# A change to a kernel

A Trainium2 kernel in Tile. Each change is traced through the code before it is run; then its result is given, and at the end why.

## The inputs

From the reference program:

~~~python
D_MODEL = 1024
BATCH = 1
SEQ = 1024
DEPTH = 2
GRID_W = 64
CTX_LEN = 256
HEAD = 64
D_RWKV = D_MODEL // 2
H_RWKV = D_RWKV // HEAD
D_CONV = D_MODEL // 4
D_FOUR = D_MODEL - D_RWKV - D_CONV
FOUR_GROUP = 64
G_FOUR = D_FOUR // FOUR_GROUP
LORA_W = 64
LORA_A = 64
LORA_G = 128
D_RWKV_IN = 3 * D_RWKV + 2 * LORA_W + 2 * LORA_A + LORA_G
RWKV_SPLITS = (D_RWKV, 2 * D_RWKV, 3 * D_RWKV, 3 * D_RWKV + LORA_W, 3 * D_RWKV + 2 * LORA_W,
               3 * D_RWKV + 2 * LORA_W + LORA_A, 3 * D_RWKV + 2 * LORA_W + 2 * LORA_A)
D_IN = D_RWKV_IN + 3 * D_CONV + D_FOUR
CONV_W = 3
N_GROUPS = 4
EXPERTS_PER_GROUP = 8
N_EXPERTS = N_GROUPS * EXPERTS_PER_GROUP
TOP_K = 2
D_EXPERT = D_MODEL // 2
MOE_BLOCK = 128
RMS_EPS = 1e-6
GN_EPS = 64e-5
kernel_name = "hybrid_rwkv7_shortconv_fourier_hmoe_dit"
_drawn_inputs = setup_inputs
def setup_inputs(seed: int = 0) -> dict:
    key = jax.random.key(seed)
    k = jax.random.split(key, 32)
    f32 = jnp.float32
    L, D = DEPTH, D_MODEL
    def nrm(i, shape, s):
        return jax.random.normal(k[i], shape, f32) * s
    return {
        "x": nrm(0, (BATCH, SEQ, D), 1.0),
        "c": nrm(1, (BATCH, D), 1.0),
        "ctx": nrm(2, (BATCH, CTX_LEN, D), 1.0),
        "c_ctx": nrm(3, (D,), 1.0),
        "ada_w": nrm(4, (L, D, 6 * D), 0.5 * D ** -0.5),
        "ada_b": nrm(5, (L, 6 * D), 0.02),
        "norm1_g": 1.0 + nrm(6, (L, D), 0.05),
        "norm2_g": 1.0 + nrm(7, (L, D), 0.05),
        "w_in": nrm(8, (L, D, D_IN), D ** -0.5),
        "mu_shift": jax.random.uniform(k[9], (L, D_RWKV_IN), f32),
        "decay_w0": jax.random.uniform(k[10], (L, 2, D_RWKV), f32, -6.0, -1.0),
        "decay_w2": nrm(11, (L, 2, LORA_W, D_RWKV), 0.5 * LORA_W ** -0.5),
        "iclr_a0": nrm(12, (L, 2, D_RWKV), 0.1),
        "iclr_a2": nrm(13, (L, 2, LORA_A, D_RWKV), 0.5 * LORA_A ** -0.5),
        "gate_g2": nrm(14, (L, LORA_G, D_RWKV), LORA_G ** -0.5),
        "k_k": 0.85 + nrm(15, (L, D_RWKV), 0.05),
        "k_a": 1.0 + nrm(16, (L, D_RWKV), 0.05),
        "r_k": nrm(17, (L, H_RWKV, HEAD), 0.1),
        "gn_w": 1.0 + nrm(18, (L, D_RWKV), 0.05),
        "gn_b": nrm(19, (L, D_RWKV), 0.02),
        "conv_w": nrm(20, (L, CONV_W, D_CONV), 0.5),
        "conv_gain": 1.0 + nrm(21, (L, D_CONV), 0.05),
        "four_gain": 1.0 + nrm(22, (L, D_FOUR), 0.05),
        "w_out": nrm(23, (L, D, D), D ** -0.5),
        "router_g_w": nrm(24, (L, D, N_GROUPS), D ** -0.5),
        "router_g_b": nrm(25, (L, N_GROUPS), 0.01),
        "router_e_w": nrm(26, (L, D, N_EXPERTS), D ** -0.5),
        "router_e_b": nrm(27, (L, N_EXPERTS), 0.01),
        "exp_gate": nrm(28, (L, N_EXPERTS, D, D_EXPERT), D ** -0.5),
        "exp_up": nrm(29, (L, N_EXPERTS, D, D_EXPERT), D ** -0.5),
        "exp_down": nrm(30, (L, N_EXPERTS, D_EXPERT, D), D_EXPERT ** -0.5),
        "final_g": 1.0 + nrm(31, (D,), 0.05),
    }
def setup_inputs(seed=0):
    import zlib
    import numpy as np
    out = dict(_drawn_inputs(seed))
    spreads = {}
    factors = {'decay_w2': 4.782,
     'iclr_a0': 5.141,
     'k_a': 2.698,
     'gn_w': 4.719,
     'gn_b': 7.865,
     'conv_gain': 3.537,
     'four_gain': 3.595,
     'router_g_b': 20.278,
     'router_e_b': 21.201,
     'norm2_g': 2.686}
    for name, (base, spread) in spreads.items():
        noise = np.random.default_rng([zlib.crc32(name.encode()), seed]).standard_normal(out[name].shape)
        drawn = base * np.exp(spread * noise) if base else spread * noise
        out[name] = __import__('jax').numpy.asarray(drawn.astype(out[name].dtype))
    for name, factor in factors.items():
        out[name] = (out[name] * factor).astype(out[name].dtype)
    return out
~~~

## The kernel

This version passes the check below. Parts that the changes do not touch are left out, as marked.

~~~python
# ... lines 1 to 6 stand in the diff
from concourse import mybir
F32 = mybir.dt.float32
F32R = mybir.dt.float32r
I32 = mybir.dt.int32
U32 = mybir.dt.uint32
AF = mybir.ActivationFunctionType
OP = mybir.AluOpType
AX = mybir.AxisListType
PSUM = bass.MemoryType.PSUM
DRAM = bass.MemoryType.DRAM
P = 128
D = 1024
L = 1024
LC = 256
T = L + LC
NT = T // P
KD = D // P
# ... lines 24 to 26 left out
NE = 32
FE = 512
C = 64
# ... lines 30 to 41 left out
NL, NH, NW, N2, NS = 14, 16, 9, 2, 14
HT, HC = T // 2, NCH // 2
# ... lines 44 to 47 left out
for _n, _w in (("g1", 8), ("mu", 15), ("w0", 8), ("a0", 8), ("kk", 4), ("ka", 4), ("rk", 4), ("gnw", 4),
# ... lines 49 to 51 left out
NV = _o
class Pace:
# ... lines 54 to 57 left out
    def go(self):
        if self.cost == self.HOLD:
            self.left = 0.0
            self.one(nullcontext())
    def start(self, stream):
        self.stream = stream
        self.cost = next(stream)
    def point(self, mm, weight):
        self.points.append((mm.ins, weight))
    def defer(self, n, fn):
        self.later.append([n, fn])
    def after(self):
        return self.tc.issue_after(self.last)
    def one(self, ctx):
# ... lines 72 to 78 left out
        while self.later and not self.open and (self.cost is None or self.later[0][0] <= 0):
            self.later.pop(0)[1]()
    def feed(self, n):
        points, self.points = self.points, []
        total = sum(w for _, w in points)
        for ins, w in points:
            self.left += w * n / total
            first = True
            while self.cost is not None and self.left > self.cost / 2:
                self.left -= self.cost
                self.one(self.tc.issue_after(ins) if first else nullcontext())
                first = False
    def free(self, n=1e9, until=None):
        while self.cost is not None and n > 0 and not (until and until()):
            n -= self.cost
            self.one(nullcontext())
class K:
    def __init__(self, tc, a):
        self.tc, self.nc, self.a = tc, tc.nc, a
    def vec(self, n, i=0, w=None):
# ... lines 99 to 105 stand in the diff
        return self.sb.tile(shape, dt, name="wk", bufs=NW)
    def st(self, shape, dt):
        self.nst = (self.nst + 1) % NS
# ... lines 109 to 114 stand in the diff
        (eng or nc.vector).tensor_tensor(lo, src, hi.bitcast(F32), op=OP.subtract)
    def consts(self, pool):
        nc, a = self.nc, self.a
        self.ident = pool.tile([P, P], F32, name="ident")
        nc.sync.dma_start(self.ident, a["ident"])
        self.res = pool.tile([P, 6], F32, name="res")
        nc.sync.dma_start(self.res, a["resmask"])
        self.ones = pool.tile([P, P], F32, name="ones")
# ... lines 123 to 131 left out
        self.io = pool.tile([P, P], F32, name="io")
        nc.sync.dma_start(self.io, a["iota"])
# ... lines 134 to 136 left out
        self.tid = pool.tile([P, 2, NT], F32, name="tid")
        nc.sync.dma_start(self.tid[:, 0], a["tokid"])
        nc.vector.tensor_scalar(self.tid[:, 1], self.tid[:, 0], float(T + 1), None, op0=OP.add)
        nc.vector.tensor_scalar(self.tid[:, 0], self.tid[:, 0], 1.0, None, op0=OP.add)
        self.iob = pool.tile([P, 8], F32, name="iob")
        nc.vector.tensor_scalar(self.iob, self.io[:, 0:8], -1000.0, None, op0=OP.add)
        self.cc = pool.tile([P, KD, 2], F32, name="cc")
        cr = pool.tile([P, KD, 2], F32, name="cr")
# ... lines 145 to 147 left out
    def ada(self, cols, wt, bt, ps, dst=None):
        nc, a = self.nc, self.a
        st = {}
        part = [slice(32 * q, 32 * q + 2) for q in range(2 * len(cols))]
        half = [(l, slice(c0 + q * 512, c0 + (q + 1) * 512)) for l, c0 in cols for q in range(2)]
        def loads(k):
            ws = []
            for l, c0 in cols:
                ws.append(wt())
                nc.sync.dma_start(ws[-1], a["ada_w"][l, k * P:(k + 1) * P, c0:c0 + 1024])
            if k == KD - 1:
# ... lines 159 to 161 left out
            return ws
        def work(k, ws):
            if k == 0:
                st["ps"] = ps()
            for q, p in enumerate(part):
                nc.tensor.matmul(st["ps"][p, :], self.cc[:, k, :], ws[q // 2][:, q % 2 * 512:q % 2 * 512 + 512],
                                 start=(k == 0), stop=(k == KD - 1))
            if k < KD - 1:
                return
            b = st["b"]
            for q, (p, (l, cs)) in enumerate(zip(part, half)):
                nc.vector.tensor_tensor(b[p, :], st["ps"][p, :], b[p, :], op=OP.add)
                if dst is None:
                    nc.sync.dma_start(self.mod[l][:, cs], b[p, :])
                    continue
                pt = ps()
                for j in range(4):
                    nc.tensor.matmul(pt[:, 2 * j:2 * j + 2], b[p, j * P:(j + 1) * P], self.ident[p, p], start=True,
                                     stop=True)
                nc.vector.tensor_copy(dst[:, 4 * q:4 * q + 4].rearrange("p q s -> p (q s)"), pt[:, :8])
        return [(lambda k=k: loads(k), lambda ws, k=k: work(k, ws)) for k in range(KD)]
    def norm_tile(self, xt, sp, n=D):
# ... lines 184 to 192 left out
    def begin(self, l):
        tc, nc = self.tc, self.nc
        self.hp = tc.alloc_tile_pool(name="hp", bufs=1, reuse_waits="tile")
        self.hh = self.hp.tile([P, KD, T], F32R, name="hh")
        self.hl_ = self.hp.tile([P, KD, T], F32R, name="hl")
        self.n1 = tc.alloc_tile_pool(name="n1", bufs=2, reuse_waits="tile")
        self.n1p = tc.alloc_tile_pool(name="n1p", bufs=2, space=PSUM, reuse_waits="tile")
        self.am = self.n1.tile([P, 8, 2], F32, name="am", bufs=1)
        self.vt = self.vts[l]
        self.pre = {}
    def begun(self):
        self.n1p.release()
        self.n1.release()
    def weights(self, l, j):
        hp = self.hp
        wr = hp.tile([P, KD, P], F32, name="wr")
        self.nc.sync.dma_start(wr, self.a["w_in"][l, j])
        wh = hp.tile([P, KD, P], F32R, name="wh", bufs=2)
        wl = hp.tile([P, KD, P], F32R, name="wl", bufs=2)
        self.split(wh, wl, wr)
# ... lines 213 to 218 left out
    def norm1(self, t0, xs):
        nc = self.nc
        n, w = len(xs), 1 if t0 < 2 else 0
        for k in range(KD):
            ps = self.n1p.tile([P, 512], F32, name="n1ps", bufs=4)
            for i, xn in enumerate(xs):
                nc.tensor.transpose(ps[:, i * P:(i + 1) * P], xn[:, k * P:(k + 1) * P], self.ident)
            hf = self.n1.tile([P, 512], F32, name="hf", bufs=3)
# ... lines 227 to 232 left out
            sl = slice(t0 * P, (t0 + n) * P)
            self.split(self.hh[:, k, sl], self.hl_[:, k, sl], hf[:, :n * P], nc.gpsimd if k % 4 == 3 else None)
    def start(self, x):
        nc, tc = self.nc, self.tc
        self.begin(0)
        wp = tc.alloc_tile_pool(name="ad", bufs=2, side="right", reuse_waits="tile")
        pp = tc.alloc_tile_pool(name="adp", bufs=1, space=PSUM, reuse_waits="tile")
        w_a = lambda: wp.tile([P, 1024], F32, name="w", bufs=10)
        p_a = lambda: pp.tile([P, 512], F32, name="ps", bufs=2)
        b_a = lambda: wp.tile([P, 512], F32, name="b", bufs=2)
        mc = self.ada([(0, 0), (0, D)], w_a, b_a, p_a, self.mc)
        xs = []
        for t in range(NT):
            xt = wp.tile([P, D], F32, name="xt", bufs=NT)
# ... lines 247 to 249 left out
            xs.append(xt)
# ... lines 251 to 256 left out
        for t0, n in ((0, 2), (2, 4), (6, 4)):
            self.norm1(t0, xs[t0:t0 + n])
        for p in (pp, wp):
            p.release()
        self.begun()
    def inproj(self, l, last):
        nc, tc, a = self.nc, self.tc, self.a
        t0_, ns = (2, 1) if last else (0, 2)
        tl = slice(t0_ * P, T)
        hh, hl = self.hh, self.hl_
        sp = tc.alloc_tile_pool(name="ip", bufs=1, reuse_waits="tile")
        un = tc.alloc_tile_pool(name="un", bufs=1, side="right", reuse_waits="tile")
        pp = tc.alloc_tile_pool(name="ipp", bufs=1, space=PSUM, reuse_waits="tile")
        qp = tc.alloc_tile_pool(name="ipq", bufs=1, space=PSUM, reuse_waits="tile")
        up = tc.alloc_tile_pool(name="unp", bufs=1, space=PSUM, side="right", reuse_waits="tile")
# ... lines 272 to 290 left out
        bk_ = [up, 2]
        def bank():
            return bk_[0].tile([P, 1024], F32, name="ps1", bufs=bk_[1])
        def project(j, use, ctx=True):
            wh, wl = self.pre.pop(j) if j in self.pre else self.weights(l, j)
# ... lines 296 to 317 left out
        def between():
# ... lines 319 to 321 left out
            if loaded:
                work, ws = loaded.pop(0)
# ... lines 324 to 333 left out
        def shifted(j, name, bufs=1, ctx=True):
# ... lines 335 to 352 left out
        def norms(p, k):
            sq = sp.tile([P, T], F32, name="v")
            nc.scalar.activation(sq, k, AF.Square, scale=self.vec("kk", p))
            def late():
                ps = qp.tile([P, 512], F32, name="pl")
# ... lines 358 to 368 left out
        def heads(p, hf, k, inv):
            kk = un.tile([P, HT], F32, name="kk", bufs=2)
# ... lines 371 to 375 left out
            nc.vector.scalar_tensor_tensor(kk, k[:, hf * HT:(hf + 1) * HT], self.vec("kk", p), ps[:, :HT],
                                           op0=OP.mult, op1=OP.mult)
# ... lines 378 to 380 left out
        def gates(p, hf, d, lw, la):
            t0 = hf * HT
# ... lines 383 to 401 left out
        def factors(p, hf, d, r, k, kk, g, kds):
# ... lines 403 to 413 left out
            lo, hi = slice(0, 64), slice(64, 128)
# ... lines 415 to 468 left out
        def inverse(u0, n, eng, new=None):
# ... lines 470 to 484 left out
            def finish():
                if new is None:
                    xt = un.tile([P, 32, 32], F32, name="zt")[:n]
                    nc.scalar.activation(xt, gt.rearrange("q i a -> q a i"), AF.Copy)
                    nc.sync.dma_start(self.diag(self.gD, j0, n), gt)
                else:
                    xs = [qp.tile([P, 512], F32, name=name)[:n].rearrange("q (a i) -> q a i", i=32)
                          for name in ("pq", "pl")]
                    for x, sl in zip(xs, (slice(0, 16), slice(16, 32))):
                        nc.scalar.activation(x, gt[:, :, sl].rearrange("q i a -> q a i"), AF.Copy)
                    nc.sync.dma_start(self.diag(self.gD, j0, n), gt)
                    xt = gt
                    for x, sl in zip(xs, (slice(0, 16), slice(16, 32))):
                        nc.scalar.activation(xt[:, sl], x, AF.Copy)
                nc.sync.dma_start(self.diag(self.xD, j0, n), xt)
            return finish
        def merge(u, new, bank="pq"):
# ... lines 502 to 505 left out
            ro = [(slice(64 * e, 64 * e + 32), slice(64 * e + 32, 64 * e + 64)) for e in range(2)]
            lo, hi = slice(0, 32), slice(32, 64)
# ... lines 508 to 531 left out
        def values(p):
            zo = yield from shifted(8 + p, "v")
            nc.sync.dma_start(self.vT[p], zo)
            def late():
                for t0 in range(0, NT, 4):
                    n = min(4, NT - t0)
                    ps = qp.tile([P, 512], F32, name="pl").rearrange("q (t e d) -> q t e d", e=2, d=C)
# ... lines 539 to 639 left out
        def stream():
# ... lines 641 to 654 left out
            cs_.append(sp.tile([P, T], F32, name="zs"))
# ... lines 656 to 672 left out
        for u, (p, hf, d) in enumerate(units):
# ... lines 674 to 680 left out
            if u % 2 == 0:
                kk, kds = heads(p, hf, rks[p][1], invs[p]), []
# ... lines 683 to 703 left out
        def beside():
# ... lines 705 to 716 left out
            bk_[:] = [tc.alloc_tile_pool(name="ips", bufs=1, space=PSUM, reuse_waits="tile"), 1]
# ... lines 718 to 724 left out
    def fourier2(self, last, sp, pp):
# ... lines 726 to 728 left out
        def first():
# ... lines 730 to 740 left out
        def finish(ps_u, v, m, n=2):
            d = sp.tile([P, 2, 256], F32, name="fd", bufs=2)
            if v is None:
                nc.scalar.activation(d[:m, :n].rearrange("q s c -> q (s c)"), ps_u, AF.Copy)
            else:
                nc.scalar.activation(d[:m, 1], ps_u, AF.Copy)
                nc.vector.tensor_tensor(d[:m, 0], d[:m, 1], v, op=OP.subtract)
                nc.vector.tensor_tensor(d[:m, 1], d[:m, 1], v, op=OP.add)
            sq = sp.tile([P, 256], F32, name="RH", bufs=2)
            ss = sp.tile([P, 2], F32, name="mean", bufs=2)
            for i in range(n):
                nc.scalar.activation(sq[:m], d[:m, i], AF.Square, accum_out=ss[:m, i:i + 1])
            r = sp.tile([P, 2], F32, name="var", bufs=2)
            nc.scalar.activation(r[:m, :n], ss[:m, :n], AF.Sqrt, bias=self.eps[:m, 0:1], scale=1.0 / 256)
            nc.vector.reciprocal(r[:m, :n], r[:m, :n])
            for i in range(n):
                nc.scalar.activation(d[:m, i], d[:m, i], AF.Copy, scale=r[:m, i:i + 1])
            return d
        def middle(_):
            alt, altr, xe = st["alt"], st["altr"], st["xe"]
            ps = pp.tile([P, 2, 256], F32, name="pl")
# ... lines 762 to 766 left out
            ps = pp.tile([P, 2, 256], F32, name="pm")
# ... lines 768 to 774 left out
        SEGS = ((LC, L, (0, 1, 2, 3), "dft_l"), (0, LC, (4,), "dft_c"))
# ... lines 776 to 780 left out
        def rows(s, lt, dt):
            s0, N, tiles, _ = SEGS[s]
            n = len(tiles)
            xe, altr, mid = st["xe"], st["altr"], st["mid"]
            ps = pp.tile([P, 2, 256], F32, name="pl")
# ... lines 786 to 795 left out
            pt = pp.tile([P, 2, 2, P], F32, name="pm")
# ... lines 797 to 800 left out
            lo = 1 if lt == 0 else 0
# ... lines 802 to 809 left out
            t0 = s0 + lt * P
# ... lines 811 to 833 left out
        return bass.AP(tensor=t.tensor, offset=t.offset + m * U_, ap=[[C, C], [U_, n], [1, C]])
    @staticmethod
    def diag(t, b, n):
        return bass.AP(tensor=t.tensor, offset=t.offset + b * Q, ap=[[Q, n], [C, 32], [1, 32]])
    def scan(self, l, last):
        nc, a = self.nc, self.a
        sp, pp = self.sc, self.scp
# ... lines 841 to 848 left out
        def load(d, n):
            hg = seq[d][n]
            ld = self.st
            RLs[d, n] = []
            for e in range(2):
                RL = ld([P, 2, 4, 2, C], F32)
                src = self.rlD[d][e].rearrange("(h s n) q p x -> h n q s (p x)", h=2, s=2)[hg // 5, hg % 5]
                nc.sync.dma_start(RL.rearrange("q s p c t -> q s (p c t)"), src)
                RLs[d, n].append(RL)
            values(d, n)
            AB = ld([P, 2, 4, 2, C], F32)
            nc.sync.dma_start(AB.rearrange("q s p c t -> q (s p c t)"), self.abD[d][hg].rearrange("q s p x -> q (s p x)"))
            ABs[d, n] = AB
            BT = ld([P, 2, 4, 2, C], F32)
            dma = nc.sync.dma_start(BT.rearrange("q c p e d -> q c (p e d)"),
                              self.btD[d][2 * hg:2 * hg + 2].rearrange("c q p x -> q c (p x)"))
            BTs[d, n] = BT
            self.last_load = dma.ins
        def order(d):
            return (1, 0) if d else (0, 1)
        def values(d, n):
            VS = self.st([P, 2, 2, 4, C], F32)
            VSs[d, n] = VS
            t0 = 2 * seq[d][n] * C
# ... lines 873 to 875 left out
        def step(d, n, i):
# ... lines 877 to 881 left out
            RS = pp.tile([P, 2, 4, C], F32, name="pR", bufs=2)
            YU = pp.tile([P, 2, 4, C], F32, name="pU", bufs=2)
# ... lines 884 to 903 left out
            nxt = (n, order(d)[1]) if i == 0 else (n + 1, order(d)[0]) if n < 9 else None
# ... lines 905 to 945 left out
    def reader(self, l):
        nc, a = self.nc, self.a
        sp, pp = self.sp, self.scp
# ... lines 949 to 1006 left out
    def weights_out(self, l):
        self.wo = []
        for k in range(KD):
            wr = self.ld([P, D], F32)
            self.nc.sync.dma_start(wr, self.a["w_out"][l, k * P:(k + 1) * P, :])
            wk = [self.hl([P, D], F32R) for _ in range(2)]
# ... lines 1013 to 1018 left out
    def outproj(self, l, last, xin, xmid, hx, readout, ots, route):
        nc, a = self.nc, self.a
        sp, pp = self.sp, self.pp
# ... lines 1022 to 1043 left out
        def transposed(src, k4, hT):
            pt = self.scp.tile([P, 4, P], F32, name="pU", bufs=2)
            for k in range(4):
                kk = k4 * 4 + k
                nc.tensor.transpose(pt[:, k, :], src[:, kk * P:(kk + 1) * P], self.ident)
            nc.scalar.activation(hT[:, k4 * 4:k4 * 4 + 4], pt, AF.Copy)
        def routing(hT):
            pr = pp.tile([P, 36], F32, name="pm")
            for k in range(KD):
                nc.tensor.matmul(pr, hT[:, k, :], rw[:, k, :], start=(k == 0), stop=(k == KD - 1))
            return pr
        def offset(md):
            hT = self.wk([P, KD, P], F32)
            for k4 in range(2):
                transposed(md[1], k4, hT)
            md[3] = sp.tile([P, 36], F32, name="lb", bufs=2)
            nc.vector.tensor_tensor(md[3], routing(hT), rb, op=OP.add)
        def project(t, ot, md, i, pair, near, at):
            tk = slice(t * P, (t + 1) * P)
            oo = [self.wk([P, KD, P], F32R) for _ in range(2)]
            self.split(oo[0], oo[1], ot, nc.gpsimd)
            xt = self.ld([P, D], F32)
            nc.sync.dma_start(xt, xin[tk, :])
            m = self.wk([P, D], F32)
            hT = self.wk([P, KD, P], F32)
            for n in range(2):
                fs = slice(n * 512, (n + 1) * 512)
                ps = pp.tile([P, 512], F32, name="pA", bufs=2)
                for k in range(KD):
                    for q, (o, w_) in enumerate(((0, 0), (0, 1), (1, 0))):
                        nc.tensor.matmul(ps, oo[o][:, k, :], w[k][w_][:, fs], start=(k == 0 and q == 0),
                                         stop=(k == KD - 1 and q == 2))
# ... lines 1076 to 1080 left out
                jobs.append([at[n], lambda n=n: transposed(m, n, hT)])
            nc.sync.dma_start(xmid[tk, :], xt)
            sq = h = self.ld([P, D], F32)
# ... lines 1084 to 1086 left out
            nc.scalar.activation(r, ss, AF.Sqrt, bias=self.eps[:, 0:1], scale=1.0 / D)
# ... lines 1088 to 1090 left out
            def logits():
# ... lines 1092 to 1094 left out
                if i == 1:
                    rt = route(pair, self.lgt)
                    next(rt)
                    jobs.append([R_AT[near][0], lambda: next(rt)])
                    jobs.append([R_AT[near][1], lambda: next(rt, None)])
            jobs.append([at[2], logits])
        pairs = self.pairs(last)
        w_a = lambda: self.xg()
        p_a = lambda: pp.tile([P, 512], F32, name="pl")
        adas = [] if last else self.ada([(l + 1, 0), (l + 1, D)], w_a, lambda: w_a()[:, :512], p_a, self.mc)
        md = None
        for j, pair in enumerate(pairs):
            if j == 0 or pairs[j - 1] == (0, 1):
                md = [*modulation(1 if pair == (0, 1) else 0), None]
                jobs.append([3, lambda md=md: offset(md)])
            for i, t in enumerate(pair):
# ... lines 1111 to 1116 left out
                project(t, ots.pop(t), md, i, pair, j == len(pairs) - 2, T_AT[i + 1 if pair == pairs[-1] else 0])
        while jobs:
            point()
    NOV = 18
    def router(self, last, R):
        nc, a = self.nc, self.a
        sp, pp = self.sp, self.pp
        V = nc.vector
        NOV = self.NOV
        def tl(shape, name, dt=F32, bufs=1):
            return self.sb.tile([P] + shape, dt, name="rt_" + name, bufs=bufs)
# ... lines 1128 to 1131 left out
        io, tri, iob = self.io, self.tri, self.iob
# ... lines 1133 to 1135 left out
        def onehot(vals, w, pre):
# ... lines 1137 to 1139 left out
            V.tensor_tensor(eq, vals, bc(mx, w), op=OP.is_equal)
# ... lines 1141 to 1144 left out
            V.tensor_tensor(eq, ib, bc(mn, w), op=OP.is_equal)
            return mx, eq
        def route(pair, lg):
# ... lines 1148 to 1163 left out
            for c, oh in enumerate((oh1, oh2)):
# ... lines 1165 to 1169 left out
            yield
            rk = pp.tile([P, n, 32], F32, name="pm")
# ... lines 1172 to 1179 left out
            rb_ = []
            for c in range(2):
                for i in range(n):
                    ro = tl([P], "ro", bufs=4)
                    V.tensor_scalar(ro, io, r[:, c, i], None, op0=OP.is_equal)
                    bo = tl([32], "bo", bufs=4)
                    V.tensor_scalar(bo, M[:, c, i], self.tid[:, c, pair[i]:pair[i] + 1], None, op0=OP.mult)
                    rb_.append((ro, bo))
            yield
            pid = pp.tile([P, 32], F32, name="pm")
            for i, (ro, bo) in enumerate(rb_):
                nc.tensor.matmul(pid, ro, bo, start=(i == 0), stop=(i == 3))
            V.tensor_tensor(ids, ids, pid, op=OP.add)
# ... lines 1193 to 1200 left out
            for i, t in enumerate(pair):
                V.tensor_copy(R["gate"][:, t, 0:1], den[:, i])
                V.tensor_tensor(R["gate"][:, t, 1:2], den[:, i], ed[:, i], op=OP.mult)
            for c in range(2):
                t2 = tl([n, 32], "t2", bufs=2)
                V.tensor_tensor(t2, M[:, c], io[:, None, 0:32].to_broadcast([P, n, 32]), op=OP.mult)
                e = tl([n, 1], "e", bufs=2)
                V.tensor_reduce(e, t2, AX.X, OP.add)
                for i, t in enumerate(pair):
                    V.tensor_copy(ea[:, c, t], e[:, i])
                    V.tensor_copy(ra[:, c, t], r[:, c, i])
        def rows(dst_g, dst_s, val, w):
            z = tl([w], "z")
            V.tensor_scalar(z, val, 0.0, 1e6, op0=OP.is_equal, op1=OP.mult)
            s = tl([w], "s")
            V.tensor_scalar(s, val, float(T), float(-T), op0=OP.is_gt, op1=OP.mult)
            V.scalar_tensor_tensor(z, z, -1.0, val, op0=OP.add, op1=OP.add)
            V.tensor_tensor(dst_g, z, s, op=OP.add)
            V.tensor_copy(dst_s, z)
        def primary():
            rows(R["gat"][:, 0:NE], R["sca"][:, 0:NE], ids, 32)
# ... lines 1222 to 1229 stand in the diff
            V.tensor_scalar(thr, io[:, 1:10], 128.0, None, op0=OP.mult)
            c9 = tl([32, 9], "c9")
            V.tensor_tensor(c9, cnt[:, :, None].to_broadcast([P, 32, 9]), thr[:, None, :].to_broadcast([P, 32, 9]),
                            op=OP.is_gt)
            ov = tl([32], "ov")
            V.tensor_reduce(ov, c9, AX.X, OP.add)
            oe = tl([32], "oe")
            on = tl([32], "on")
            V.memset(on, 1.0)
            V.tensor_tensor_scan(oe, on, ov, 0.0, op0=OP.mult, op1=OP.add)
            os_ = tl([32], "os")
            V.tensor_tensor(os_, oe, ov, op=OP.subtract)
            V.tensor_copy(R["nov"], oe[0:1, 31:32])
            xq = tl([NOV, 32], "xq")
            V.tensor_tensor(xq, oe[:, None, :].to_broadcast([P, NOV, 32]),
                            io[:, 0:NOV, None].to_broadcast([P, NOV, 32]), op=OP.is_le)
            xs = tl([NOV], "xs")
# ... lines 1247 to 1253 stand in the diff
                V.tensor_tensor(b9, r.to_broadcast([P, m, 9]), thr[:, None, :].to_broadcast([P, m, 9]), op=OP.is_ge)
                b = tl([m, 1], "b")
                V.tensor_reduce(b, b9, AX.X, OP.add)
                eq = tl([m, 32], "eq")
                V.tensor_tensor(eq, e.to_broadcast([P, m, 32]), io[:, None, 0:32].to_broadcast([P, m, 32]), op=OP.is_equal)
                V.tensor_tensor(eq, eq, os_[:, None, :].to_broadcast([P, m, 32]), op=OP.mult)
                o = tl([m, 1], "o")
                V.tensor_reduce(o, eq, AX.X, OP.add)
                V.tensor_tensor(o, o, b, op=OP.add)
# ... lines 1263 to 1277 stand in the diff
        nc, tc, a = self.nc, self.tc, self.a
        sp, pp = self.sp, self.pp
# ... lines 1280 to 1325 stand in the diff
                    for i, (xi, wi) in enumerate(PASS):
                        nc.tensor.matmul(o, x.xT[xi][:, kk, :], w[wi][:, k, :], start=(kk == 0 and i == 0),
                                         stop=(kk == KD - 1 and i == 2))
        def act(x):
            x.s = self.sb.tile([P, 512], F32, name="s2", bufs=N2)
# ... lines 1331 to 1374 stand in the diff
            ex = nc.values_load(R["ovx"][0:1, bass.ds(i, 1)], min_val=0, max_val=NE - 1)
            ix = []
            for n in ("gat", "sca"):
                idx = sp.tile([P, 1], I32, name="idx" + n, bufs=1)
# ... lines 1379 to 1391 stand in the diff
        self.nc.sync.dma_start(xt, xmid[t * P:(t + 1) * P, :])
        return xt
    def combine(self, l, last, xmid, yb, R, xout, xts):
        nc, a = self.nc, self.a
        sp, sb = self.n1, self.sb
        rw_ = {}
        if not last:
            self.scales()
        def row(src):
            r = self.xg()
            nc.sync.dma_start(r, src[None, :].to_broadcast([P, D]))
            return r
        fg = row(a["final_g"]) if last else None
        xs, t0 = [], 2 if last else 0
        for t in range(2 if last else 0, NT):
            w = 1 if t < 2 else 0
            if w not in rw_:
                rw_[w] = row(self.mod[l][w, 5 * D:6 * D])
# ... lines 1410 to 1412 left out
            tk = slice(t * P, (t + 1) * P)
            xt = xts.pop(0) if xts else self.residual(xmid, t)
            y0 = sp.tile([P, D], F32, name="y0", bufs=5)
            nc.sync.dma_start(y0, yb[t * P:(t + 1) * P, :])
            y1 = sp.tile([P, D], F32, name="y1", bufs=3)
            nc.sync.dma_start(y1, yb[T + t * P:T + (t + 1) * P, :])
            nc.scalar.activation(y0, y0, AF.Copy, scale=R["gate"][:, t, 0:1])
# ... lines 1420 to 1425 left out
            nc.scalar.activation(r, ss, AF.Sqrt, bias=self.eps[:, 0:1], scale=1.0 / D)
            nc.vector.reciprocal(r, r)
            if last:
                nc.vector.scalar_tensor_tensor(xt, xt, r, fg, op0=OP.mult, op1=OP.mult)
                nc.sync.dma_start(xout[(t - 2) * P:(t - 1) * P, :], xt)
                continue
            nc.sync.dma_start(xout[tk, :], xt)
            nc.vector.tensor_scalar(y0, xt, r, None, op0=OP.mult)
            xs.append(y0)
            if t % 2:
                self.norm1(t0, xs)
                t0, xs = t + 1, []
def dft(n, scale):
    k = np.arange(n)
    ang = 2 * np.pi * ((k[:, None] * k[None, :]) % n) / n
    return (np.cos(ang) * scale), (np.sin(ang) * scale)
def host(inputs):
    f = lambda v: np.ascontiguousarray(np.asarray(v), dtype=np.float32)
    I = {k: np.asarray(v) for k, v in inputs.items()}
    A = {}
    A['x0'] = f(np.concatenate([I['ctx'][0], I['x'][0]], 0))
    A['cc'] = f(np.stack([I['c'][0], I['c_ctx']], -1).reshape(8, 128, 2).transpose(1, 0, 2))
    A['ada_w'] = f(I['ada_w']); A['ada_b'] = f(I['ada_b'])
    A['w_in'] = f(I['w_in'].reshape(2, 8, 128, 23, 128).transpose(0, 3, 2, 1, 4))
    cols = []
    def col(v):
        cols.append(v.reshape(2, -1, 128).transpose(0, 2, 1))
    col(I['norm1_g']); col(I['mu_shift']); col(I['decay_w0'].reshape(2, -1)); col(I['iclr_a0'].reshape(2, -1))
    col(I['k_k']); col(I['k_a']); col(I['r_k'].reshape(2, -1)); col(I['gn_w']); col(I['gn_b'])
    col(I['conv_w'].reshape(2, -1)); col(I['conv_gain']); col(I['four_gain']); col(I['norm2_g'])
    col(I['ada_b'])
    A['vecs'] = f(np.concatenate(cols, -1))
    p = np.arange(128)
    rm = np.zeros((128, 6), np.float32)
    for j in range(4): rm[:, j] = p % 4 == j
    for j in range(2): rm[:, 4 + j] = p % 2 == j
    A['resmask'] = rm
    A['ident'] = np.eye(128, dtype=np.float32)
    c, s = dft(64, 1.0)
    z = np.zeros((64, 64))
    A['dft_ch'] = f(np.concatenate([np.block([[c, z], [z, c]]), np.block([[s, z], [z, s]])], 1))
    for n, nm in ((1024, 'dft_l'), (256, 'dft_c')):
        c, s = dft(n, 1 / np.sqrt(n * 64))
        m = np.stack([c, s])[:, :n // 2, :n // 2]
        k = n // 256
        A[nm] = f(m.reshape(2, k, 128, k, 128).transpose(3, 2, 0, 1, 4))
    alt = (1.0 - 2.0 * (np.arange(128) % 2))[:, None] / np.sqrt(np.array([1024.0, 256.0]) * 64)[None, :]
    A['alt_c'] = f(alt)
    A['alt_r'] = f(alt.T[None])
    return A
def host2(A, inputs):
    f = lambda v: np.ascontiguousarray(np.asarray(v), dtype=np.float32)
    I = {k: np.asarray(v) for k, v in inputs.items()}
    A['decay_w2'] = f(I['decay_w2'].reshape(2, 128, 512)); A['iclr_a2'] = f(I['iclr_a2'].reshape(2, 128, 512)); A['gate_g2'] = f(I['gate_g2'])
    i = np.arange(64)
    s, t = i[:, None], i[None, :]
    m = np.zeros((128, 2, 2, 128), np.float32)
    ab = -1.0 * (s < t)
    for d in range(2):
        if d == 0: rb, ak, rk = s <= t, s < t, s <= t
        else: rb, ak, rk = s + t <= 63, s + t > 63, s >= t
        m[0:64, d, 0] = np.concatenate([ab, rb], 1); m[64:, d, 0] = np.concatenate([ak, rk], 1)
        m[0:64, d, 1] = np.concatenate([ak, rk], 1); m[64:, d, 1] = np.concatenate([ab, rb], 1)
    A['amask'] = m
    return A
def host3(A, inputs):
    f = lambda v: np.ascontiguousarray(np.asarray(v), dtype=np.float32)
    I = {k: np.asarray(v) for k, v in inputs.items()}
    A['w_out'] = f(I['w_out'])
    rw = np.concatenate([I['router_g_w'], I['router_e_w']], -1)
    A['router_w'] = f(rw.reshape(2, 8, 128, 36).transpose(0, 2, 1, 3))
    A['router_b'] = f(np.concatenate([I['router_g_b'], I['router_e_b']], -1))
    A['norm2_g'] = f(I['norm2_g']); A['final_g'] = f(I['final_g'])
    A['iota'] = f(np.broadcast_to(np.arange(128), (128, 128)))
# ... lines 1500 to 1506 stand in the diff
    k = K(tc, a)
    dp = tc.alloc_tile_pool(name="scratch", bufs=1, space=DRAM)
    def dram(name, shape):
        return dp.tile(shape, F32, name=name)
    k.mod = [dram(f"mod{l}", [2, 6 * D]) for l in range(DEPTH)]
    k.rlD = [[dram(f"rlD{d}{e}", [NCH, P, 4, 2 * C]) for e in range(2)] for d in range(2)]
    k.abD = [dram(f"abD{d}", [NCH // 2, P, 2, 4, 2 * C]) for d in range(2)]
# ... lines 1514 to 1518 left out
    k.oT = dram("oT", [KD, P, T])
# ... lines 1520 to 1524 left out
    xs = [a["x0"], dram("x1", [T, D])]
    xmid, hx = dram("xmid", [T, D]), dram("hx", [T, D])
    yb = dram("yb", [2 * T, D])
    cp = tc.alloc_tile_pool(name="const", bufs=1)
    k.consts(cp)
    vts = []
    for l in range(DEPTH):
        vts.append(cp.tile([P, NV], F32, name=f"vt{l}"))
        nc.sync.dma_start(vts[l], a["vecs"][l])
    nb = NE + k.NOV
    k.vts = vts
    R = {"gate": cp.tile([P, NT, 2], F32, name="gate"), "gat": cp.tile([P, nb], I32, name="gat"),
         "sca": cp.tile([P, nb], I32, name="sca"), "nov": cp.tile([1, 1], I32, name="nov"),
         "ovx": cp.tile([1, k.NOV], I32, name="ovx")}
    k.start(xs[0])
    for l in range(DEPTH):
        last = l == DEPTH - 1
        beside = k.inproj(l, last)
        k.sc = tc.alloc_tile_pool(name="sc", bufs=2, side="right", reuse_waits="tile")
        k.scp = tc.alloc_tile_pool(name="scp", bufs=1, space=PSUM, side="right", reuse_waits="tile")
        fill = None
        for step, _ in enumerate(k.scan(l, last)):
            if fill is None:
# ... lines 1548 to 1553 stand in the diff
                wout, ots, early, begun = k.weights_out(l), {}, [], step
            b = step - begun
            if F_AT[0] * b // F_AT[1] > F_AT[0] * (b - 1) // F_AT[1]:
                next(fill, None)
            next(wout, None)
            if step >= E_AT[0]:
                if not early:
                    early = [(t, readout(t, True)) for t in k.pairs(last)[0]]
                    plan = [0, 1] + [None] * E_AT[1] + [0, 1]
                if plan:
                    i = plan.pop(0)
                    if i is not None:
                        with tc.issue_after(k.last_load):
                            next(early[i][1])
        assert fill is not None
        for g in (fill, wout):
            for _ in g:
                pass
        for t, g in early or [(t, readout(t)) for t in k.pairs(last)[0]]:
            ots[t] = k.whole(g)
        k.sc.release()
        k.sb = tc.alloc_tile_pool(name="v", bufs=2, side="right", reuse_waits="tile")
        route, primary, finish = k.router(last, R)
# ... lines 1577 to 1585 stand in the diff
        else:
            k.begin(l + 1)
        k.combine(l, last, xmid, yb, R, out if last else xs[1], xts)
        if last:
            k.n1.release()
        else:
            k.begun()
        k.sb.release()
    cp.release()
    dp.release()
def kernel(**inputs):
    from concourse.bass_utils import run_bass_kernel_spmd
    A = host3(host2(host(inputs), inputs), inputs)
    nc = bacc.Bacc("TRN2", target_bir_lowering=False, num_devices=1)
    arrays, args = {}, {}
    for n, v in A.items():
        arrays[f"in_{n}"] = v
        args[n] = nc.dram_tensor(f"in_{n}", v.shape, mybir.dt.from_np(v.dtype), kind="ExternalInput").ap()
    out = nc.dram_tensor("out_y", (L, D), F32, kind="ExternalOutput").ap()
# ... lines 1605 to 1607 left out
    return np.asarray(r.results[0]["out_y"]).reshape(1, L, D)
~~~

## The check

Each version is built for the chip and then run in the instruction-level simulator with its race detector on. The run must end, and the outputs must be finite and agree with the reference within bounds. A version can fail by a data race, a semaphore race, a deadlock, NaN or inf, wrong values, a read of memory that it has not written, or a refusal by the build. The simulator fills memory that was never written with NaN and refuses most reads of bytes that still belong to an earlier tile. Tile gives a tile its slot at its first write; tiles of one tag take their slots in the order in which the code first writes them, while other ready work may be reordered; a deadlock over slots is found when the kernel is built.

## Change 1, to the kernel above

~~~diff
--- before.py
+++ after.py
@@ -1,6 +1,6 @@
 import math
 import numpy as np
-from contextlib import nullcontext
+from contextlib import contextmanager, nullcontext
 import concourse.bass as bass
 import concourse.tile as tile
 import concourse.bacc as bacc
@@ -99,7 +99,9 @@
         o, ww = VOFF[n]
         return self.vt[:, o + i:o + i + (w or 1)]
     def ld(self, shape, dt):
-        return self.sp.tile(shape, dt, name="ld", bufs=NL)
+        return self.lp.tile(shape, dt, name="ld", bufs=NL)
+    def ld2(self):
+        return self.lp.tile([P, 2 * D], F32, name="ld2", bufs=NL // 2)
     def hl(self, shape, dt):
         return self.sp.tile(shape, dt, name="hl", bufs=NH)
     def wk(self, shape, dt):
@@ -109,6 +111,23 @@
         return self.sc.tile(shape, dt, name=f"st{self.nst}", bufs=1)
     def xg(self):
         return self.sb.tile([P, D], F32, name="xg", bufs=3)
+    @contextmanager
+    def in_order(self):
+        tc = self.tc
+        cur = self.nc.cur_bb
+        traced = cur.bb.instructions
+        first = traced[-1]
+        yield
+        assert self.nc.cur_bb is cur
+        start = next(k for k in reversed(range(len(traced))) if traced[k] is first) + 1
+        before = {}
+        for i in traced[start:]:
+            if i.engine == mybir.EngineType.SP:
+                continue
+            if i.engine in before:
+                tc.add_manual_dep(i, before[i.engine], mybir.DependencyInfo(mybir.DependencyClass.NoSync,
+                                                                            mybir.DependencyReason.DATA), reason="in_order")
+            before[i.engine] = i.name
     def split(self, hi, lo, src, eng=None):
         nc = self.nc
         nc.scalar.activation(hi, src, AF.Copy)
@@ -1222,8 +1241,10 @@
         def finish():
             t0 = 2 if last else 0
             m = NT - t0
+            yield
             ct = pp.tile([P, 32], F32, name="pl")
             nc.tensor.matmul(ct, self.ones, S, start=True, stop=True)
+            yield
             cnt = tl([32], "cnt")
             V.tensor_copy(cnt, ct)
             thr = tl([9], "thr")
@@ -1247,7 +1268,10 @@
             V.tensor_reduce(xs, xq, AX.X, OP.add)
             V.tensor_scalar(xs, xs, 31.0, None, op0=OP.min)
             V.tensor_copy(R["ovx"], xs[0:1, :])
-            pid = pp.tile([P, NOV], F32, name="pl")
+            val = tl([NOV], "val")
+            V.memset(val, 0.0)
+            yield
+            yield
             for c in range(2):
                 r, e = ra[:, c, t0:], ea[:, c, t0:]
                 b9 = tl([m, 9], "b9")
@@ -1263,15 +1287,21 @@
                 V.tensor_tensor(o, o, b9[:, :, 0:1], op=OP.mult)
                 V.tensor_scalar(o, o, -1.0, None, op0=OP.add)
                 V.scalar_tensor_tensor(b, b, -128.0, r, op0=OP.mult, op1=OP.add)
-                for i in range(m):
-                    ro = tl([P], "ro", bufs=4)
-                    V.tensor_scalar(ro, io, b[:, i], None, op0=OP.is_equal)
-                    bo = tl([32], "bo", bufs=4)
-                    V.tensor_scalar(bo[:, :NOV], io[:, 0:NOV], o[:, i], self.tid[:, c, t0 + i:t0 + i + 1],
-                                    op0=OP.is_equal, op1=OP.mult)
-                    nc.tensor.matmul(pid, ro, bo[:, :NOV], start=(c == 0 and i == 0), stop=(c == 1 and i == m - 1))
-            val = tl([NOV], "val")
-            V.tensor_copy(val, pid)
+                for i0 in range(0, m, 2):
+                    rb_ = []
+                    for i in (i0, i0 + 1):
+                        ro = tl([P], "ro", bufs=4)
+                        V.tensor_scalar(ro, io, b[:, i], None, op0=OP.is_equal)
+                        bo = tl([32], "bo", bufs=4)
+                        V.tensor_scalar(bo[:, :NOV], io[:, 0:NOV], o[:, i], self.tid[:, c, t0 + i:t0 + i + 1],
+                                        op0=OP.is_equal, op1=OP.mult)
+                        rb_.append((ro, bo))
+                    yield
+                    pid = pp.tile([P, NOV], F32, name="pl")
+                    for i, (ro, bo) in enumerate(rb_):
+                        nc.tensor.matmul(pid, ro, bo[:, :NOV], start=i == 0, stop=i == 1)
+                    V.tensor_tensor(val, val, pid, op=OP.add)
+                    yield
             rows(R["gat"][:, NE:], R["sca"][:, NE:], val, NOV)
         return route, primary, finish
     def experts(self, l, hx, yb, R, finish, xmid, t0):
@@ -1280,46 +1310,42 @@
         xgs = [self.xg() for _ in range(3)]
         for xg in xgs:
             nc.gpsimd.memset(xg, 0.0)
-        PIECES = [("exp_gate", 2), ("exp_up", 2)] * 4 + [("exp_down", 1)] * 4
         class Expert:
             pass
-        def load(x):
-            e = x.e
-            for i, (name, kh) in enumerate(PIECES):
-                src = a[name][l, e] if isinstance(e, int) else a[name][l, bass.ds(e, 1)].rearrange("o d f -> (o d) f")
-                h = i // 2 if i < 8 else i - 8
-                w = self.ld([P, kh, src.shape[1]], F32)
-                nc.sync.dma_start(w, src.rearrange("(k q) f -> q k f", q=P)[:, h * kh:(h + 1) * kh, :])
-                x.ws.append(w)
-                yield
-        def expert(e, gat, sca, xg, nxt=None):
+        def expert(e, gat, sca, xg):
             x = Expert()
-            x.e, x.xg, x.sca, x.nxt, x.ws, x.head = e, xg, sca, nxt, [], False
-            x.load = load(x)
+            x.e, x.xg, x.sca, x.w, x.cut = e, xg, sca, {}, {}
             nc.gpsimd.indirect_dma_start(out=xg, out_offset=None, in_=hx,
                                          in_offset=bass.IndirectOffsetOnAxis(ap=gat, axis=0),
                                          bounds_check=T - 1, oob_is_err=False)
             return x
-        def cut(x, i):
-            w = x.ws[i]
-            hi, lo = (self.hl(list(w.shape), F32R) for _ in range(2))
-            self.split(hi, lo, w, nc.gpsimd if i in (3, 9) or x.head and i < 8 else None)
-            if x.nxt is not None:
-                next(x.nxt.load)
-            return hi, lo
-        def turn(x):
-            x.xT = [self.wk([P, KD, P], F32R) for _ in range(2)]
-            for k4 in range(2):
-                pt = pp.tile([P, 4, P], F32, name=("pm", "pl")[k4])
-                for k in range(4):
-                    kk = k4 * 4 + k
-                    nc.tensor.transpose(pt[:, k, :], x.xg[:, kk * P:(kk + 1) * P], self.ident)
-                self.split(x.xT[0][:, k4 * 4:k4 * 4 + 4], x.xT[1][:, k4 * 4:k4 * 4 + 4], pt)
-            x.g = self.scp.tile([P, 512], F32, name="pR", bufs=2)
-            x.u = self.scp.tile([P, 512], F32, name="pU", bufs=2)
+        def load(x, i):
+            e = x.e
+            name, h = ("exp_gu", i) if i < 4 else ("exp_dn", i - 4)
+            src = a[name][l, e, h] if isinstance(e, int) else a[name][l, bass.ds(e, 1), h].rearrange("o q f -> (o q) f")
+            w = self.ld2()
+            nc.sync.dma_start(w, src)
+            x.w[i] = w.rearrange("q (g k f) -> q g k f", g=2, k=2 if i < 4 else 1)
+        def cut(x, *pieces, pool=None):
+            for i in pieces:
+                w = x.w[i // 2][:, i % 2]
+                hi, lo = (self.hl(list(w.shape), F32R) for _ in range(2))
+                self.split(hi, lo, w, nc.gpsimd if i == pool else None)
+                x.cut[i] = hi, lo
+        def turn(x, k4):
+            if k4 == 0:
+                x.xT = [self.wk([P, KD, P], F32R) for _ in range(2)]
+            pt = pp.tile([P, 4, P], F32, name=("pl", "pm")[k4])
+            for k in range(4):
+                kk = k4 * 4 + k
+                nc.tensor.transpose(pt[:, k, :], x.xg[:, kk * P:(kk + 1) * P], self.ident)
+            self.split(x.xT[0][:, k4 * 4:k4 * 4 + 4], x.xT[1][:, k4 * 4:k4 * 4 + 4], pt)
         PASS = ((0, 0), (0, 1), (1, 0))
         def up(x, h):
-            gw, uw = cut(x, 2 * h), cut(x, 2 * h + 1)
+            if h == 0:
+                x.g = self.scp.tile([P, 512], F32, name="pR", bufs=2)
+                x.u = self.scp.tile([P, 512], F32, name="pU", bufs=2)
+            gw, uw = x.cut.pop(2 * h), x.cut.pop(2 * h + 1)
             for k in range(2):
                 kk = 2 * h + k
                 for o, w in ((x.g, gw), (x.u, uw)):
@@ -1331,44 +1357,97 @@
             nc.scalar.activation(x.s, x.g, AF.Sigmoid)
             nc.vector.tensor_tensor(x.s, x.s, x.g, op=OP.mult)
             nc.vector.tensor_tensor(x.s, x.s, x.u, op=OP.mult)
+        def turned(x):
+            pt = pp.tile([P, 4, P], F32, name="pm")
+            x.h = self.wk([P, 2, 4, P], F32R)
+            for f2 in (slice(0, 2), slice(2, 4)):
+                for f in range(f2.start, f2.stop):
+                    nc.tensor.transpose(pt[:, f, :], x.s[:, f * P:(f + 1) * P], self.ident)
+                self.split(x.h[:, 0, f2], x.h[:, 1, f2], pt[:, f2])
         def down(x):
-            pt = pp.tile([P, 4, P], F32, name="pm")
+            x.y = [pp.tile([P, 512], F32, name="pA", bufs=2) for _ in range(2)]
             for f in range(4):
-                nc.tensor.transpose(pt[:, f, :], x.s[:, f * P:(f + 1) * P], self.ident)
-            h = self.wk([P, 2, 4, P], F32R)
-            self.split(h[:, 0], h[:, 1], pt)
-            y = [pp.tile([P, 512], F32, name="pA", bufs=2) for _ in range(2)]
-            for f in range(4):
-                dw = cut(x, 8 + f)
+                dw = x.cut.pop(8 + f)
                 for i, (hi_, wi) in enumerate(PASS):
                     for n in range(2):
-                        nc.tensor.matmul(y[n], h[:, hi_, f, :], dw[wi][:, 0, n * 512:(n + 1) * 512],
+                        nc.tensor.matmul(x.y[n], x.h[:, hi_, f, :], dw[wi][:, 0, n * 512:(n + 1) * 512],
                                          start=(f == 0 and i == 0), stop=(f == 3 and i == 2))
+        def out(x):
             o = self.wk([P, D], F32)
             for n in range(2):
-                nc.scalar.activation(o[:, n * 512:(n + 1) * 512], y[n], AF.Copy)
+                nc.scalar.activation(o[:, n * 512:(n + 1) * 512], x.y[n], AF.Copy)
             nc.gpsimd.indirect_dma_start(out=yb, out_offset=bass.IndirectOffsetOnAxis(ap=x.sca, axis=0), in_=o,
                                          in_offset=None, bounds_check=2 * T - 1, oob_is_err=False)
         def slot(e):
             return expert(e, R["gat"][:, e:e + 1], R["sca"][:, e:e + 1], xgs[e % 3])
-        x = slot(0)
-        for _ in x.load:
-            pass
-        x.nxt, x.head = slot(1), True
-        turn(x)
-        up(x, 0)
+        order = [(0, i) for i in range(4)]
         for e in range(NE):
-            for h in range(1, 4):
-                up(x, h)
-            act(x)
-            if x.nxt is not None:
-                turn(x.nxt)
-                x.nxt.nxt = slot(e + 2) if e + 2 < NE else None
-                up(x.nxt, 0)
-            down(x)
-            x = x.nxt
-            if e == 2:
-                finish()
+            order += [(e + 1, 0)] * (e + 1 < NE) + [(e, 4), (e, 5)] + [(e + 1, i) for i in (1, 2, 3)] * (e + 1 < NE)
+        asked = iter(order)
+        xs = {}
+        def ask():
+            e, i = next(asked, (None, None))
+            if e is not None:
+                load(xs[e], i)
+        late = finish()
+        with self.in_order():
+            for e in range(3):
+                xs[e] = slot(e)
+            for _ in range(NL // 2):
+                ask()
+            x = xs[0]
+            for h in range(3):
+                cut(x, 2 * h, 2 * h + 1)
+                ask()
+            turn(x, 0)
+            turn(x, 1)
+            turn(xs[1], 0)
+            up(x, 0)
+            cut(x, 6, 7)
+            ask()
+            cut(xs[1], 0)
+            for e in range(NE):
+                x, n1, n2 = xs[e], xs.get(e + 1), xs.get(e + 2)
+                if e:
+                    out(xs.pop(e - 1))
+                if e + 3 < NE:
+                    xs[e + 3] = slot(e + 3)
+                if n1:
+                    cut(n1, 1)
+                    ask()
+                if e >= 2:
+                    next(late, None)
+                up(x, 1)
+                cut(x, 8)
+                if n1:
+                    turn(n1, 1)
+                cut(x, 9)
+                ask()
+                up(x, 2)
+                cut(x, 10, 11)
+                ask()
+                up(x, 3)
+                if e >= 2:
+                    next(late, None)
+                act(x)
+                if n1:
+                    up(n1, 0)
+                    cut(n1, 2, 3, pool=3)
+                    ask()
+                turned(x)
+                if n2:
+                    turn(n2, 0)
+                down(x)
+                if n1:
+                    cut(n1, 4, 5)
+                    ask()
+                    cut(n1, 6, 7)
+                    ask()
+                if n2:
+                    cut(n2, 0)
+            for _ in late:
+                pass
+            out(x)
         xts = [self.residual(xmid, t) for t in range(t0, t0 + 4)]
         nov = nc.values_load(R["nov"], min_val=0, max_val=self.NOV)
         with tc.For_i(0, nov, 1) as i:
@@ -1379,13 +1458,18 @@
                 nc.vector.tensor_copy(idx, R[n][:, bass.ds(i + NE, 1)])
                 ix.append(idx)
             x = expert(ex, ix[0], ix[1], xgs[0])
-            for _ in x.load:
-                pass
-            turn(x)
+            for i in range(6):
+                load(x, i)
+            turn(x, 0)
+            turn(x, 1)
             for h in range(4):
+                cut(x, 2 * h, 2 * h + 1)
                 up(x, h)
             act(x)
+            turned(x)
+            cut(x, 8, 9, 10, 11)
             down(x)
+            out(x)
         return xts
     def residual(self, xmid, t):
         xt = self.wk([P, D], F32)
@@ -1500,7 +1584,9 @@
     i = np.arange(128)
     A['tri'] = f(i[:, None] < i[None, :])
     A['tokid'] = f(np.arange(10)[None, :] * 128 + i[:, None])
-    for n in ('exp_gate', 'exp_up', 'exp_down'): A[n] = f(I[n])
+    gu = np.stack([I['exp_gate'], I['exp_up']], 2).reshape(2, 32, 2, 4, 2, 128, 512)
+    A['exp_gu'] = f(gu.transpose(0, 1, 3, 5, 2, 4, 6).reshape(2, 32, 4, 128, 2048))
+    A['exp_dn'] = f(I['exp_down'].reshape(2, 32, 2, 2, 128, 1024).transpose(0, 1, 2, 4, 3, 5).reshape(2, 32, 2, 128, 2048))
     return A
 def trace(tc, a, out):
     nc = tc.nc
@@ -1548,6 +1634,7 @@
                 if next(beside, True) is None:
                     continue
                 k.sp = tc.alloc_tile_pool(name="w", bufs=2, reuse_waits="tile")
+                k.lp = tc.alloc_tile_pool(name="ldp", bufs=1, reuse_waits="tile")
                 k.pp = tc.alloc_tile_pool(name="wp", bufs=1, space=PSUM, reuse_waits="tile")
                 readout = k.reader(l)
                 fill = k.fill(k.fourier2(last, k.sp, k.pp))
@@ -1577,9 +1664,12 @@
         with tc.issue_after(k.last_load):
             k.outproj(l, last, xs[l], xmid, hx, readout, ots, route)
         primary()
+        k.lp.release()
+        k.lp = tc.alloc_tile_pool(name="lde", bufs=1, reuse_waits="tile")
         xts = k.experts(l, hx, yb, R, finish, xmid, 2 if last else 0)
         k.scp.release()
         k.pp.release()
+        k.lp.release()
         k.sp.release()
         if last:
             k.n1 = tc.alloc_tile_pool(name="n1", bufs=2, reuse_waits="tile")
~~~

### Trace

1. Hunks in order.
- Import of `contextmanager`.
- `ld` moves from `self.sp` to `self.lp`; new tag `ld2`, `[P, 2048]` F32, `NL // 2` = 7 slots.
- New `in_order`: a manual NoSync edge from each non-SP instruction to the previous one of its engine.
- `finish` becomes a generator. Its `ct` and `pid` are PSUM tiles of tag `pl`; `pid` becomes one tile per two tokens, summed into `val`.
- Expert rewrite: `load`, `cut`, `turn`, `up`, `turned`, `down`, `out`. PSUM tags are `pl`, `pm`, `pR`, `pU`, `pA`; SBUF tags include `ld2`, `hl`, `wk`, `xg`.
- Main loop software-pipelined under `in_order`; the dynamic overflow loop is adapted.
- Host arrays `exp_gu` and `exp_dn` replace three.
- `lp` pools `ldp` and `lde` are allocated and released.

2. Host layout. `exp_gu`: `np.stack(..., 2)` gives (2,32,2,1024,512), reshaped to (2,32,g=2,h=4,k=2,q=128,f=512). Transpose (0,1,3,5,2,4,6) gives l,e,h,q,g,k,f. The view `"q (g k f) -> q g k f", g=2, k=2` agrees: piece 2h is gate, 2h+1 is up. `exp_dn`: 512 rows become (2,2,128), giving l,e,h,q,g,f; the view has k=1, and piece 8+f is load 4+f//2, half f%2. Row f*128+q matches `x.h[:, :, f]`. Closed.

3. SBUF space. `ld` had 14 × 4096 = 57344 bytes per partition; `ld2` has 7 × 8192 = 57344. `ldp` is released before `lde` is allocated, so they need not coexist. The new `val` was already a tag. Growth is small, so no total is needed.

4. Load slots. Do the seven `ld2` slots stall? The first seven asks are (0,0..3),(1,0),(0,4),(0,5). The eighth, (1,1), needs the slot of (0,0), whose readers are cuts 0 and 1, traced just before that ask. The next asks follow `cut(x,2,3)`, `cut(x,4,5)` and `cut(x,6,7)`. At e=0 `cut(n1, 1)` finishes (1,0) before the following ask, and cuts 8,9 and 10,11 free (0,4) and (0,5). SP is exempt from the ordering, and each reuse has an earlier-traced reader. Closed.

5. `hl` slots: 16 tiles are 8 pairs. The head cuts 0..5 (6 pairs), `up(x,0)` consumes two, then 6,7 and piece 0 of expert 1 make 7. At e=0 piece 1 makes 8; `up(x,1)` consumes two before cut 8; then turns of cut and up keep the count at 8 or below: 7 after 8, 8 after 9, 6 after `up(x,2)`, 8 after 10,11, 6 after `up(x,3)`, 4 after `up(n1,0)`, 6 after n1's 2,3. `down` leaves 2, then 4,5,6,7 make 6 and n2's 0 makes 7, as at the start. Closed.

6. `xg` and gathers: `slot(e + 3)` at trip e writes `xgs[e % 3]`, whose last readers, `turn(n1,1)` of trip e-1, are traced earlier. Tile tracks that WAR. Closed.

7. The generator count: two yields ahead of `cnt`, two after `val`, and, for m=10, 5 pairs × 2 classes × 2 = 20. Sixty calls are available from e=2 to 31, so it ends, and `next(late, None)` tolerates the end. `rows` into `R["gat"][:, NE:]` precedes the overflow loop. With m=8 the pairs still divide evenly.

8. What sits between the halves of `finish`? At e=2 the first `next(late, None)`, before `up(x, 1)`, stops at the first bare `yield`. The second, after `up(x, 3)`, runs `ct = pp.tile([P, 32], F32, name="pl")` and `nc.tensor.matmul(ct, self.ones, S, ...)`, then yields. The reader `V.tensor_copy(cnt, ct)` runs only at the third call, in trip e=3 before its `up(x, 1)`.

9. Between those two, trip e=2 traces `act(x)`, `up(n1, 0)`, `cut(n1, 2, 3, pool=3)`, `turned(x)`, and `if n2: turn(n2, 0)`. Here n2 is `xs.get(4)`, created at e=1 by `xs[e + 3] = slot(e + 3)`, so the branch is taken. `turn` with k4=0 takes `name=("pl", "pm")[k4]`, which is `pl`, from the same `pp` = `self.pp`.

10. How many `pl` slots are there? `k.pp = tc.alloc_tile_pool(name="wp", bufs=1, space=PSUM, ...)`, and neither `ct` nor `turn`'s `pt` passes `bufs`. One slot. The tag's order of first writes is `ct`, then `pt` for expert 4. So the first transpose of `turn(xs[4], 0)` needs `ct`'s release, and that release depends on every accessor of `ct`, including `V.tensor_copy(cnt, ct)`.

11. Can the copy be moved ahead, since it is otherwise ready after the `ct` matmul? The main loop is inside `with self.in_order():`. Its post-pass links `i` to `before[i.engine]` for every non-SP instruction traced in the block, those of `late` included. `cnt`'s copy is a VectorE instruction. Earlier in VectorE's chain stands the subtract that ends `self.split(x.xT[0]..., x.xT[1]..., pt)` of `turn(n2, 0)`: `(eng or nc.vector).tensor_tensor(lo, src, hi.bitcast(F32), ...)`, with no `eng` passed.

12. The cycle: transpose into `pt` waits for `ct`'s release; release waits for `tensor_copy(cnt, ct)`; that copy is ordered behind the split's VectorE subtract; the subtract reads `pt` and waits for the transposes. Without the manual edges the copy could be scheduled early; with them it cannot. The edges being NoSync does not help, since they fix issue order, and the Trainium skill's PSUM page calls VectorE's queue strict FIFO.

13. Does the same happen for `pid`? There the tile, both matmuls and the `tensor_tensor(val, val, pid)` sit between one pair of yields, so no other `pl` tile intervenes. Likewise `turn`'s own `pt` is written and read within one call, and `turned` uses `pm` complete in itself. Of these tiles only `ct` is held across a yield.

14. Remaining places. In `down`, two `pA` tiles per expert are read by `out` at the next trip before the next `down`; PE's `up(x,1)` does not need them. `pR` and `pU` have two slots each: `up(n1,0)` takes the second while `act(x)` has read the first. The dynamic loop reuses the name `i` only after the index copies; six loads fit seven slots. No other fault stands out.

15. Weighing. The `ct` cycle depends on no data and no schedule: the one-slot tag, the trace order and the forced VectorE order fix it in both layers. It should appear when the scheduler finds no ready instruction, before any simulation, so the forecast is a deadlock over the `pl` slot found at build.

Verdict before the run: it deadlocks (chance of passing: 5 in 100).

### Result

The version deadlocked.

~~~text
DeadlockException: Deadlock detected!
Tile xg_16646 (needed by I-16647, InstDMACopy from kernel.py::1486) is waiting for a slot of tag 'xg' (without tag= or offset=, a tile's tag is its name) of pool 'v' (bufs=3); all of that tag's slots are held by xg_10618, xg_10619, xg_10620.
Tile pl_11194 (needed by I-11195, InstMatmult from kernel.py::1341) is waiting for a slot of tag 'pl' (without tag= or offset=, a tile's tag is its name) of pool 'wp' (bufs=1); all of that tag's slots are held by pl_11152.
Tile ld2_11235 (needed by I-11236, InstDMACopy from kernel.py::1327) is waiting for a slot of tag 'ld2' (without tag= or offset=, a tile's tag is its name) of pool 'lde' (bufs=7); all of that tag's slots are held by ld2_11003, ld2_11058, ld2_11068, ld2_11087, ld2_11116, ld2_11138, ld2_11180.
If the tiles on a line above must be live at the same time, raise bufs= for their tag or give some of them another tag.
  line 1695, in kernel: with tile.TileContext(nc, schedule_with_timeline_sim=True) as tc:
~~~

## Trying a fix

Steps 8 to 12 found this fault. `pl_11194` is `pt` of `turn(xs[4], 0)`, and its holder `pl_11152` is `ct`; the `ld2_11235` and `xg_16646` waits follow from that block. Dropping the `yield` between matmul and copy keeps `ct`'s reader ahead of the turn.

~~~diff
--- before.py
+++ after.py
@@ -1245,5 +1245,4 @@
             ct = pp.tile([P, 32], F32, name="pl")
             nc.tensor.matmul(ct, self.ones, S, start=True, stop=True)
-            yield
             cnt = tl([32], "cnt")
             V.tensor_copy(cnt, ct)
~~~

The `ct` matmul and its VectorE copy now fall into one call of `late`, before `turn(n2, 0)`, so `pl` is free in every forced order; each `pid` already is. Step counts shrink by one out of 60 available calls, and no tile or space is added. The cycle stopped scheduling at trip 2, so a slot fault or a race in later trips or in the overflow loop could still be hidden; recounts of `hl`, `wk` and `ld2` show none. Chance of passing: 87 in 100.

The patched version passed the check.

The pass confirms that reading `ct` before the pause removes the deadlock; it tests none of the change's other parts alone, and the patched version was not run on a chip. The patch cures the fault. It gives up one pause: the copy and the threshold work now precede the VectorE work of `act(x)` in trip e=2, with no other work between matmul and copy. In the router's `finish` no other `pl` tile is held across a `yield`.

## Why change 1 failed

The rule that decides the case: a tag's only slot is freed after the last reader of its tile, so that reader must not be ordered behind work that needs the slot. It comes from the code and the message. In the starting kernel the allocation, matmul and copy of `ct` ran in one call, and there was no `in_order` to forbid an early copy.

On a chip. The build stops while the instructions are being ordered, so no program exists and nothing reaches a chip.

The trace in hindsight. The forecast was right. Steps 8 to 12 decided it, and they hold. Step 1's "one tile per two tokens" should read two token tiles of 128 tokens each, since `i` counts the `m = NT - t0` tiles. Step 6 names the last reader rightly for trips from e=1 on; at e=0 it is the `turn(x, 1)` ahead of the loop, which is also traced earlier. The recount agrees: 7 × 8192 = 57344 bytes, at most 8 of 8 `hl` pairs, and 24 yields for m=10 against 60 calls, 23 in the patched version. The trace named no second fault, and the run showed none. The layout, slots and `pid` pairs of steps 2 to 7 and 13 are in the patched version, which passed as a whole.

To carry over. When a routine becomes a generator interleaved under a forced per-engine order, check each tile held across a `yield` against the slots of its tag: its last read must not be ordered behind work that waits for the later tile that takes its slot. Tracing that read before the later tile's first write is a sure way to keep this.
